# A change to a kernel

A Trainium2 kernel in raw Bass. Each change is traced through the code before it is run; then its result is given, and at the end why.

## The inputs

From the reference program:

~~~python
D_MODEL = 1024
BATCH = 1
SEQ = 512
DEPTH = 2
N_META = 16
CHUNK = 128
EPS = 1e-6
SSD_HEADS = 16
SSD_HEAD_DIM = 64
SSD_INNER = SSD_HEADS * SSD_HEAD_DIM
SSD_GROUPS = 4
SSD_STATE = 128
SSD_CONV = 4
SSD_XBC = SSD_INNER + 2 * SSD_GROUPS * SSD_STATE
RET_HEADS = 4
RET_QK_DIM = 256
RET_V_DIM = 256
RET_QK_WIDTH = RET_HEADS * RET_QK_DIM
RET_WIDTH = RET_HEADS * RET_V_DIM
SB_HEADS = 16
SB_HEAD_DIM = 64
SB_WIDTH = SB_HEADS * SB_HEAD_DIM
LRU_WIDTH = 1024
LRU_BLOCKS = 8
LRU_BLOCK = LRU_WIDTH // LRU_BLOCKS
LRU_CONV = 4
LRU_C = 8.0
FFN_DIM = 2816
FFN_CONV = 3
MIX0_IN = SSD_INNER + SSD_XBC + SSD_HEADS + 2 * RET_QK_WIDTH + 2 * RET_WIDTH
MIX0_OUT = SSD_INNER + RET_WIDTH
MIX1_IN = 3 * SB_WIDTH + 2 * LRU_WIDTH
MIX1_OUT = SB_WIDTH + LRU_WIDTH
kernel_name = 'hybrid_ssd_retention_stickbreak_rglru_block'
~~~

The reference program's inputs, by name, type and shape:

~~~text
x: float32 [1, 512, 1024]
meta_tokens: float32 [16, 1024]
l0_mix_norm: float32 [1024]
l0_w_in: float32 [1024, 7184]
l0_ssd_conv_w: float32 [4, 2048]
l0_ssd_conv_b: float32 [2048]
l0_ssd_dt_bias: float32 [16]
l0_ssd_a_log: float32 [16]
l0_ssd_d: float32 [16]
l0_ssd_norm: float32 [1024]
l0_ret_norm: float32 [1024]
l0_w_out: float32 [2048, 1024]
l0_ffn_norm: float32 [1024]
l0_ffn_w_in: float32 [1024, 5632]
l0_ffn_conv_w: float32 [3, 5632]
l0_ffn_conv_b: float32 [5632]
l0_ffn_w_out: float32 [2816, 1024]
l1_mix_norm: float32 [1024]
l1_w_in: float32 [1024, 5120]
l1_lru_conv_w: float32 [4, 1024]
l1_lru_conv_b: float32 [1024]
l1_lru_wa: float32 [8, 128, 128]
l1_lru_ba: float32 [1024]
l1_lru_wx: float32 [8, 128, 128]
l1_lru_bx: float32 [1024]
l1_lru_lambda: float32 [1024]
l1_w_out: float32 [2048, 1024]
l1_ffn_norm: float32 [1024]
l1_ffn_w_in: float32 [1024, 5632]
l1_ffn_conv_w: float32 [3, 5632]
l1_ffn_conv_b: float32 [5632]
l1_ffn_w_out: float32 [2816, 1024]
final_norm: float32 [1024]
~~~

## The kernel

This version passes the check below. Parts that the changes do not touch are left out, as marked.

~~~python
import concourse.bass as bass
from concourse import mybir
from contextlib import ExitStack
P = 128
D_MODEL, SEQ, N_META = 1024, 512, 16
T = SEQ + N_META
H2 = T // 2
KD = D_MODEL // P
EPS = 1e-6
SSD_HEADS, SSD_GROUPS, HEAD = 16, 4, 64
HPG = SSD_HEADS // SSD_GROUPS
RET_HEADS = 4
# ... lines 13 to 71 left out
def build(nc, x_h, vec_h, cst_h, dec_h, w_dt, w_ssd, w_ret, w_out0, w_fi0, w_fo0, w_l1, w_out1, w_fi1, w_fo1,
# ... lines 73 to 76 left out
    with ctx:
# ... lines 78 to 100 left out
        with scope() as mix:
# ... lines 102 to 137 left out
            with scope() as s3:
# ... lines 139 to 154 left out
                lt, lb = (sb(n, [P, T], f32, s3) for n in ("lt", "lb"))
# ... lines 156 to 170 left out
        sp_ = ctx.enter_context(nc.psum_tensor("small", [P, 4, 512], f32))
# ... lines 172 to 204 left out
        xc_done, gates_done, tri_done, la_done, lb_done, root1_done = (
            sem(n) for n in ("xc_done", "gates_done", "tri_done", "la_done", "lb_done", "root1_done"))
        z_done, l_done, spf_done, suf_done, w_done, pv_done, so_done = (
            sem(n) for n in ("z_done", "l_done", "spf_done", "suf_done", "w_done", "pv_done", "so_done"))
        tvs_done, svtok_done, tso_done, ysb_done, gu_done, gth_done, ylru_done = (
            sem(n) for n in ("tvs_done", "svtok_done", "tso_done", "ysb_done", "gu_done", "gth_done", "ylru_done"))
# ... lines 211 to 215 left out
        def _(sp):
            def unit(w, src, kt=KD):
                wait_count(sp, lo_done, w.v - 1)
                sp.dma_start(raw[w.par][:, 0:kt * P], src).then_inc(raw_in[w.par], 16)
            for c in range(KD // 2):
                sp.dma_start(hT[:, 2 * c:2 * c + 2, :], x_h[:, 2 * c:2 * c + 2, :]).then_inc(h_in[c], 16)
                if c == 0:
                    unit(At(0, 0, 0), w_dt[0])
            unit(At(0, 0, 1), w_ssd[0])
            for c in range(1, 6):
                unit(At(6, 0, W_SSD + c), w_ssd[c])
            with sp.Fori(1, SSD_GROUPS) as g:
                for c in range(6):
                    unit(At(6, g, W_SSD + c), w_ssd[6 * g + c])
            for c in range(8):
                unit(At(8, 0, W_RET + c), w_ret[c])
            with sp.Fori(1, RET_HEADS) as r:
                for c in range(8):
                    unit(At(8, r, W_RET + c), w_ret[8 * r + c])
            def stream(base, n, src, kt=KD):
                with sp.Fori(0, n // 2) as i:
                    for s in range(2):
                        unit(At(2, i, base + s), src[2 * i + s], kt)
# ... lines 239 to 241 left out
            def l1_pair(i):
                for b in range(2):
                    for c in range(5):
# ... lines 245 to 250 left out
                        unit(At(10, i, W_L1 + 5 * b + c), w_l1[10 * i + 5 * b + c])
# ... lines 252 to 262 left out
        def _(pe):
# ... lines 264 to 393 left out
                def tile(i, s, first_pair):
                    for kh in range(per):
                        gemm(At(2 * per, i, wb + per * s + kh), At(2, i, tb + s), rhs_hi, rhs_lo, k0=kh * kt, kt=kt,
                             first=kh == 0, last=kh == per - 1, ready=ready if first_pair and s == 0 else None)
                for s in range(2):
                    tile(0, s, True)
                with pe.Fori(1, KD // 2) as i:
                    for s in range(2):
                        tile(i, s, False)
            def ffn_in(wb, tb, n):
                for s in range(2):
                    hgemm(At(2, 0, wb + s), At(2, 0, tb + s), ready=(nlo_done, KD * n) if s == 0 else None,
                          after=norm_behind(n) if s == 0 else None)
                with pe.Fori(1, KF) as i:
                    for s in range(2):
                        hgemm(At(2, i, wb + s), At(2, i, tb + s))
            project(W_OUT0 + KD, T_OUT0 + KD, y_hi, y_lo, KD, (ylo_done, KD), per=1)
            ffn_in(W_FI0, T_FI0, 1)
            project(W_FO0, T_FO0, hid_hi, hid_lo, KH, (hlo_done, 0))
            def scores(n, b, e):
                rows = slice(HEAD * e, HEAD * (e + 1))
                causal([ks[b][rows, :]], [qs[b][rows, :]], None, once=True)
                for j, _, _, bk, c0, _ in (PIECES[0], *PIECES[2:]):
                    ins = pe.matmul(sp_[0:SZ[j], bk, c0:c0 + SZ[j]], ident_b[0:SZ[j], 0:SZ[j]],
                                    never[0:SZ[j], 0:SZ[j]], start=False, stop=True, skip_group_check=True)
                ins.then_inc(z_done, 1)
            def suffix(n, e):
                head = 2 * n + e
                if e == 0:
                    pe.wait_ge(svtok_done, n + 1)
                for k, (bk, c0, w, at) in enumerate(OWN_BANKS):
                    pe.wait_ge(sphi_done, 3 * head + k + 1)
                    pe.matmul(sp_[:, bk, c0:c0 + w], neg_r[:, 0, :], sp_hi[:, at:at + w], start=False, stop=True,
                              skip_group_check=True)
                pe.wait_ge(spf_done, head + 1)
                for bk, c0, w, at in OWN_BANKS:
                    pe.matmul(sp_[:, bk, c0:c0 + w], neg_r[:, 0, :], sp_lo[:, at:at + w], start=False, stop=True,
                              skip_group_check=True)
                pe.wait_ge(lathi_done, 3 * head + 3)
                for bk, c0, w, _, part in LATER_BANKS:
                    pe.matmul(sp_[:, bk, c0:c0 + w], neg_r[:, 1, :], later_hi[part][:, 0:w], start=False, stop=True,
                              skip_group_check=True)
                pe.wait_ge(latlo_done, 3 * head + 3)
                for bk, c0, w, _, part in LATER_BANKS:
                    ins = pe.matmul(sp_[:, bk, c0:c0 + w], neg_r[:, 1, :], later_lo[part][:, 0:w], start=False,
                                    stop=True, skip_group_check=True)
                ins.then_inc(suf_done, 1)
            def values(n, e):
                pe.wait_ge(w_done, 2 * n + e + 1)
                wait_count(pe, so_done, 2 * n + e)
                mix_values(wts[e], lambda j: sv_tok[0:SZ[j], j, HEAD * e:HEAD * (e + 1)],
                           lambda i: sp_[0:SZ[i], 3, HEAD * i:HEAD * (i + 1)], pv_done)
            def heads_out(n):
                pe.wait_ge(so_done, 2 * n + 2)
                for i in range(NT):
                    dst = sp_[:, 3, P * i:P * (i + 1)] if i < 4 else sp_[:, 1, 32:32 + SZ[4]]
                    ins = pe.transpose(dst, so_tok[0:SZ[i], i, :], ident[0:SZ[i], 0:SZ[i]])
                ins.then_inc(tso_done, 1)
            def gates(n, b, half_n):
                pe.wait_ge(xc_done, n + 1)
                pe.wait_ge(gw_in[b], 16 * (half_n + 1))
                for gate, (b0, b1, c1) in enumerate(((0, 1, 0), (2, 1, 16))):
                    pe.matmul(sp_[:, b0, 0:512], gw[b][:, gate * P:(gate + 1) * P], xc[:, 0:512],
                              start=True, stop=True)
                    ins = pe.matmul(sp_[:, b1, c1:c1 + 16], gw[b][:, gate * P:(gate + 1) * P], xc[:, 512:T],
                                    start=True, stop=True)
                ins.then_inc(gates_done, 1)
            def v_out(n):
                wait_count(pe, ysb_done, n)
                for i in range(4):
                    pe.transpose(sp_[:, 3, P * i:P * (i + 1)], vs[:, P * i:P * (i + 1)], ident)
                for e, (bk, c0) in enumerate(V_LAST):
                    ins = pe.matmul(sp_[0:SZ[4], bk, c0:c0 + HEAD], vs[:, 512:T], ident[:, HEAD * e:HEAD * (e + 1)],
                                    start=True, stop=True)
                ins.then_inc(tvs_done, 1)
            def l1_small(i, b, unit, k):
                n = 2 * i + b
                before = not (isinstance(n, int) and n == 0)
                if (unit, k) == (0, 3) and before:
                    values(n - 1, 1)
                if (unit, k) == (0, 7):
                    if before:
                        heads_out(n - 1)
                    gates(n, b, i)
                if (unit, k) == (1, 3):
# ... lines 479 to 487 stand in the diff
                if (unit, k) == (4, 7):
                    suffix(n, 1)
            def l1_block(i, b, ready=None):
                for c in range(5):
                    def after(k):
                        l1_small(i, b, c, k)
                    hgemm(At(10, i, W_L1 + 5 * (b + 1) + c), At(10, i, T_L1 + 5 * (b + 1) + c),
                          ready=ready if c == 0 else None, after=after)
            for c in range(5):
                hgemm(At(10, 0, W_L1 + c), At(10, 0, T_L1 + c), ready=(nlo_done, 2 * KD) if c == 0 else None,
                      after=norm_behind(2) if c == 0 else None)
            for b in range(2):
                l1_block(0, b)
            with pe.Fori(1, 3) as i:
                for b in range(2):
                    l1_block(i, b)
            l1_block(3, 0)
            l1_block(3, 1, ready=(ylo_done, 2 * KD))
            for c in range(5, 8):
                def after(k):
                    if c == 5 and k == 3:
                        values(7, 1)
                    if c == 5 and k == 7:
                        heads_out(7)
                hgemm(At(0, 0, W_OUT1 + c), At(0, 0, T_OUT1 + c), after=after)
            project(W_OUT1 + KD, T_OUT1 + KD, y_hi, y_lo, KD, (ylo_done, 3 * KD), per=1)
            ffn_in(W_FI1, T_FI1, 3)
            project(W_FO1, T_FO1, hid_hi, hid_lo, KH, (hlo_done, KF))
            sum_squares(4)
        @block.scalar
        def _(act):
            ch = Chain(act, a_seq)
            def split_hi(w, kt=KD):
                act.wait_ge(raw_in[w.par], 16 * (w.half + 1))
                wait_count(act, unit_done, w.v - 1)
                act.activation(whi[w.par][:, 0:kt * P], raw[w.par][:, 0:kt * P], ACT.Copy).then_inc(hi_done, 1)
                act.wait_ge(hi_done, w.v + 1)
            def gained(n, m):
                act.activation(hn_hi[:, m, :], hT[:, m, :], ACT.Copy, scale=pcol(NORMS[n], m)).then_inc(nhi_done, 1)
            def square(n, m, s):
                wait_count(act, acc_done, KD * n + m - 1)
                act.activation(sq[:, s, :], hT[:, m, :], ACT.Square).then_inc(sq_done, 1)
            def root(n):
                act.wait_ge(ssq_done, n + 1)
                act.activation(halves(rstd[:]), sp_[:, 0:2, 0:H2], ACT.Sqrt, scale=1.0 / D_MODEL,
                               bias=eps_col[:, 0:1]).then_inc(root_done, 1)
            act.dma_start(vec[:], vec_h).then_inc(vec_in, 16)
            act.dma_start(cst[:], cst_h[:, 0:5 * P]).then_inc(const_in, 16)
            act.wait_ge(vec_in, 16)
            for m in range(KD):
                if m % 2 == 0:
                    act.wait_ge(h_in[m // 2], 16)
                gained(0, m)
                if m == 0:
                    split_hi(At(0, 0, 0))
                square(0, m, m % 2)
            split_hi(At(0, 0, 1))
            split_hi(At(6, 0, W_SSD + 1))
            act.wait_ge(prep_done, 1)
            root(0)
            act.activation(aexp[:], pcol("ssd_alog", rows=16), ACT.Exp).then_inc(aexp_done, 1)
            split_hi(At(6, 0, W_SSD + 2))
            act.wait_ge(dtx_done, 1)
            ch.link(act.activation(dtl, dtx, ACT.Abs))
            ch.link(act.activation(dtl, dtl, ACT.Exp, scale=-1.0))
            act.activation(dtl, dtl, ACT.Ln, bias=1.0).then_inc(dtl_done, 1)
            def load_bc(g):
                src = cs_d[bass.ds(HPG * g, HPG), :].unsqueeze(0).to_broadcast([P, HPG, T])
                act.dma_start(cs_bc[:], src).then_inc(bc_in, 16)
            def ssd_silu(g):
                act.wait_ge(conv_done, 4 * (g + 1))
                act.activation(xcv[:], xcv[:], ACT.Silu)
                act.wait_ge(pair_free[(T_SSD + 4) % 2], (T_SSD + 4) // 2 + 1 + 3 * g)
                act.activation(zc[:, 0, :], zc[:, 0, :], ACT.Silu)
            def ssd_small(g, step):
                if step == 0:
                    act.wait_ge(pair_free[(T_SSD + 5) % 2], (T_SSD + 5) // 2 + 1 + 3 * g)
                    act.activation(zc[:, 1, :], zc[:, 1, :], ACT.Silu).then_inc(silu_done, 1)
                if step == 1:
                    act.wait_ge(txs_done, g + 1)
# ... lines 568 to 592 left out
                if step == 6:
                    act.wait_ge(tout_done, g + 1)
                    for c in range(2):
                        act.activation(yT[:, 2 * g + c, 0:512], sp_[:, 2 * c, :], ACT.Copy, scale=pcol("ssd_norm", 2 * g + c))
                        ins = act.activation(yT[:, 2 * g + c, 512:T], sp_[:, 2 * c + 1, 0:16], ACT.Copy,
                                             scale=pcol("ssd_norm", 2 * g + c))
# ... lines 599 to 646 left out
                    ssd_small({0: SSD_GROUPS - 2, 6: SSD_GROUPS - 1}[c], 6)
                if c == 6:
                    act.wait_ge(yout_done, SSD_GROUPS)
                    act.dma_start(rope[:], cst_h[:, 5 * P:5 * P + 2 * T].rearrange("p (a t) -> p a t", a=2))\
                       .then_inc(tab_in, 16)
                    act.dma_start(rdec[:], dec_h).then_inc(tab_in, 16)
            ret_gate(0, 0)
            def ret_stage(r):
                for c in range(8):
                    split_hi(At(8, r, W_RET + c + 1))
                    if c == 0:
                        ret_gate(r - 1, 1)
                    if c == 7:
                        ret_gate(r, 0)
                    ret_small(r - 1, c)
            ret_stage(1)
            with act.Fori(2, RET_HEADS) as r:
                ret_stage(r)
            def y_part(dst, tiles, wb):
                for k, y in enumerate(tiles):
                    act.activation(dst[:, k, :], yT[:, y, :], ACT.Copy).then_inc(yhi_done, 1)
                    if k == 3:
                        split_hi(At(0, 0, wb + 1))
            act.wait_ge(unit_done, W_OUT0)
            y_part(hn_hi, EARLY[0], W_OUT0)
            ret_gate(RET_HEADS - 1, 1)
            ret_small(RET_HEADS - 1, 1)
            for c in range(1, 8):
                split_hi(At(0, 0, W_OUT0 + c + 1))
            def project(wb, tb, kt, n, per=2, following=True):
                def tile(i, s, m, last=False):
                    if per == 1 and not last:
                        split_hi(At(2, i, wb + s + 2))
                    if per == 2 and (following or not last):
                        split_hi(At(4, i, wb + 2 * s + 2), KD if last else kt)
                    if per == 2 and not last:
                        split_hi(At(4, i, wb + 2 * s + 3), kt)
                    t = At(2, i, tb + s)
                    act.wait_ge(pair_free[t.par], t.half + 1)
                    square(n, m, s)
                    if following:
                        gained(n, m)
                for s in range(2):
                    tile(0, s, s)
                with act.Fori(1, KD // 2 - 1) as i:
                    for s in range(2):
                        tile(i, s, 2 * i + s)
                tile(KD // 2 - 1, 0, KD - 2)
                tile(KD // 2 - 1, 1, KD - 1, last=True)
            def ffn_in(wb, tb, L):
                def gate(i):
                    act.wait_ge(cg_done, KF * L + i)
                    act.activation(cg[:], cg[:], ACT.Silu).then_inc(sg_done, 1)
                def hid(i):
                    act.wait_ge(hidf_done, KF * L + i)
                    act.activation(hid_hi[:, i - 1, :], hidf[:], ACT.Copy).then_inc(hhi_done, 1)
                split_hi(At(2, 0, wb + 2))
                def pair(i, kt=KD):
                    split_hi(At(2, i, wb + 1))
                    gate(i)
                    split_hi(At(2, i, wb + 2), kt)
                    hid(i)
                pair(1)
                with act.Fori(2, KF - 1) as i:
                    pair(i)
                pair(KF - 1, KH)
                split_hi(At(2, KF, wb + 1), KH)
                gate(KF)
                hid(KF)
            act.wait_ge(yret_done, RET_HEADS)
            y_part(y_hi, LATE[0], W_OUT0 + KD)
            project(W_OUT0 + KD, T_OUT0 + KD, KD, 1, per=1)
            split_hi(At(2, 0, W_FI0 + 1))
            root(1)
            ffn_in(W_FI0, T_FI0, 0)
            project(W_FO0, T_FO0, KH, 2)
            split_hi(At(10, 0, W_L1 + 1))
            root(2)
            act.wait_ge(spl_done, 1)
            ch.link(act.activation(nspt[:], pcol("lru_lam", 0, 8), ACT.Abs))
# ... lines 727 to 733 stand in the diff
                    ins = act.activation(lbuf[:, at:at + w], sp_[:, b, 0:w], ACT.Abs)
# ... lines 735 to 741 stand in the diff
                for k, (b, w, at) in enumerate(reversed(BANKS)):
                    act.wait_ge(sum_done, 3 * (2 * n + e) + k + 1)
                    if b == 2:
                        act.activation(sp_hi[0:SZ[4], FULL:CAUSAL], spb[0:SZ[4], FULL:CAUSAL], ACT.Copy)
                    act.activation(sp_hi[:, at:at + w], spb[:, at:at + w], ACT.Copy).then_inc(sphi_done, 1)
                act.wait_ge(later_done, 2 * n + e + 1)
                for _, _, w, at, part in LATER_BANKS:
                    act.activation(later_hi[part][:, 0:w], later[:, at:at + w], ACT.Copy).then_inc(lathi_done, 1)
            def load_exp():
                act.activation(idle_a[:, 0:1], eps_col[:], ACT.Exp)
            def weigh(n, e):
                act.wait_ge(suf_done, 2 * n + e + 1)
                wait_count(act, pv_done, 2 * n + e - 1)
                for b, w, at in BANKS:
                    act.activation(wts[e][:, at:at + w], sp_[:, b, 0:w], ACT.Exp)
                act.activation(wts[e][0:SZ[4], FULL:CAUSAL], sp_[0:SZ[4], 2, 416:432], ACT.Exp).then_inc(w_done, 1)
            def l1_gates(n):
                act.wait_ge(gates_done, n + 1)
                wait_count(act, ylru_done, n)
                for dst, gate, (b0, b1, c1) in ((tr, 0, (0, 1, 0)), (ti, 1, (2, 1, 16))):
                    act.activation(dst[:, 0:512], sp_[:, b0, 0:512], ACT.Tanh, scale=0.5, bias=hb_col(gate, n))
                    ins = act.activation(dst[:, 512:T], sp_[:, b1, c1:c1 + 16], ACT.Tanh, scale=0.5,
                                         bias=hb_col(gate, n))
                ins.then_inc(tri_done, 1)
                act.wait_ge(tri_done, n + 1)
                act.activation(lt[:], tr, ACT.Tanh, scale=nsp_col(n), bias=nsp_col(n))
                act.activation(la, tr, ACT.Exp, scale=nsp_col(n), bias=nsp_col(n)).then_inc(la_done, 1)
                act.wait_ge(gu_done, n + 1)
                act.activation(ge, ge, ACT.Tanh, scale=GELU_C).then_inc(gth_done, 1)
            def l1_v(n):
# ... lines 772 to 778 stand in the diff
                ins.then_inc(svtok_done, 1)
            def l1_heads_out(n, following=True):
                act.wait_ge(tso_done, n + 1)
                act.activation(yT[:, n, 0:512], sp_[:, 3, :], ACT.Copy)
                if following:
                    act.wait_ge(gates_done, n + 2)
                act.activation(yT[:, n, 512:T], sp_[:, 1, 32:48], ACT.Copy).then_inc(ysb_done, 1)
            def hb_col(gate, n):
                return hb[:, gate, bass.ds(n, 1)]
            def nsp_col(n):
# ... lines 789 to 794 stand in the diff
                    split_hi(At(10, i, W_L1 + 5 * (b + 1) + c))
                before = not (isinstance(n, int) and n == 0)
                if before:
                    weigh(n - 1, 1)
                if early:
                    act.wait_ge(unit_done, W_OUT1)
                    y_part(hn_hi, EARLY[1], W_OUT1)
# ... lines 802 to 818 stand in the diff
            with act.Fori(1, 3) as i:
                ch.enter(i, 1, 8)
                for b in range(2):
                    l1_block(i, b)
            ch.leave(1, 3)
            l1_block(3, 0)
# ... lines 825 to 830 stand in the diff
            act.wait_ge(ysb_done, 8)
            act.wait_ge(ylru_done, 8)
            y_part(y_hi, LATE[1], W_OUT1 + KD)
            project(W_OUT1 + KD, T_OUT1 + KD, KD, 3, per=1)
            split_hi(At(2, 0, W_FI1 + 1))
            root(3)
            ffn_in(W_FI1, T_FI1, 1)
            project(W_FO1, T_FO1, KH, 4, following=False)
            root(4)
        @block.vector
        def _(ve):
            ch = Chain(ve, v_seq)
            def split_lo(w, kt=KD):
                ve.wait_ge(hi_done, w.v + 1)
                n = slice(0, kt * P)
                ve.tensor_tensor(wlo[w.par][:, n], raw[w.par][:, n], whi[w.par][:, n].bitcast(f32),
                                 ALU.subtract).then_inc(lo_done, 1)
                ve.wait_ge(lo_done, w.v + 1)
            def gained(n, m):
                ve.wait_ge(nhi_done, KD * n + m + 1)
                ve.scalar_tensor_tensor(hn_lo[:, m, :], hT[:, m, :], pcol(NORMS[n], m), hn_hi[:, m, :].bitcast(f32),
                                        ALU.mult, ALU.subtract).then_inc(nlo_done, 1)
            def add_squares(n, m, s, first=False):
                ve.wait_ge(sq_done, KD * n + m + 1)
                if first:
                    wait_count(ve, ssq_done, n)
                    ve.tensor_copy(acc[:], sq[:, s, :]).then_inc(acc_done, 1)
                else:
                    ve.wait_ge(acc_done, KD * n + m)
                    ve.tensor_tensor(acc[:], acc[:], sq[:, s, :], ALU.add).then_inc(acc_done, 1)
            def invert(n):
                ve.wait_ge(root_done, n + 1)
                ve.reciprocal(rstd[:], rstd[:]).then_inc(rstd_done, 1)
                ve.wait_ge(rstd_done, n + 1)
            def evacuate(w, t, dst, scale=None):
                ve.wait_ge(unit_done, w.v + 1)
                if scale is None:
                    ins = ve.tensor_tensor(dst, gout(t.par), halves(rstd[:]), ALU.mult)
                else:
                    ins = ve.scalar_tensor_tensor(dst, gout(t.par), scale, halves(rstd[:]), ALU.mult, ALU.mult)
                ins.then_inc(pair_free[t.par], 1)
            def conv(dst, src, taps, w0, b0, link, done):
                link(ve.tensor_scalar(dst, src[:, taps - 1:taps - 1 + T], w0(taps - 1), b0, ALU.mult, ALU.add))
                for k in range(taps - 2, -1, -1):
                    ins = ve.scalar_tensor_tensor(dst, src[:, k:k + T], w0(k), dst, ALU.mult, ALU.add)
                    if k:
                        link(ins)
                ins.then_inc(done, 1)
            for s in range(2):
                ve.memset(ub[:, s, 0:3], 0.0)
            ve.memset(neg_half[:], -0.5)
            ve.memset(one_row, 1.0)
            ve.memset(eps_col[:], EPS).then_inc(prep_done, 1)
            ve.wait_ge(vec_in, 16)
            for m in range(KD):
                if m % 2 == 0:
                    ve.wait_ge(h_in[m // 2], 16)
                gained(0, m)
                if m == 0:
                    split_lo(At(0, 0, 0))
                add_squares(0, m, m % 2, first=m == 0)
            split_lo(At(0, 0, 1))
            ve.wait_ge(const_in, 16)
            ve.tensor_copy(ident_b[:], ident)
            ve.tensor_copy(never[:], cst[:, 4 * P:5 * P])
            ve.tensor_copy(neg_r[:], cst[:, 2 * P:4 * P].rearrange("p (a c) -> p a c", a=2))
            split_lo(At(6, 0, W_SSD + 1))
            invert(0)
            ve.wait_ge(unit_done, 1)
            ve.tensor_tensor(halves(dtx), gp[0][0:16, :, 0:H2], halves(rstd[0:16, :]),
                             ALU.mult).then_inc(pair_free[0], 1)
            ve.wait_ge(pair_free[0], 1)
            ve.tensor_scalar(dtx, dtx, pcol("ssd_dtb", rows=16), None, ALU.add).then_inc(dtx_done, 1)
            def ssd_tile(g, c):
                w, t = At(6, g, W_SSD + c), At(6, g, T_SSD + c)
                if c >= 4:
                    wait_count(ve, tz_done, g)
                    evacuate(w, t, halves(zc[:, c - 4, :]))
                    return
                wait_count(ve, conv_done, 4 * g + c - 1)
# ... lines 911 to 1140 left out
                def tile(i, s, m, last=False):
                    if per == 1 and not last:
                        split_lo(At(2, i, wb + s + 2))
                    if per == 2 and (following or not last):
                        split_lo(At(4, i, wb + 2 * s + 2), KD if last else kt)
                    if per == 2 and not last:
                        split_lo(At(4, i, wb + 2 * s + 3), kt)
                    add_tile(At(2 * per, i, wb + per * s + per - 1), At(2, i, tb + s), m)
                    add_squares(n, m, s, first=isinstance(m, int) and m == 0)
                    if following:
                        gained(n, m)
# ... lines 1152 to 1218 left out
            def soft(n, e):
                first = 3 * (2 * n + e)
                def add(k):
                    b, w, at = BANKS[2 - k]
                    ve.scalar_tensor_tensor(spb[:, at:at + w], sp_[:, b, 0:w], 0.0, lbuf[:, at:at + w], ALU.max,
                                            ALU.add).then_inc(sum_done, 1)
                ve.wait_ge(l_done, first + 1)
                ve.scalar_tensor_tensor(spb[0:SZ[4], FULL:CAUSAL], sp_[0:SZ[4], 2, 416:432], 0.0,
                                        lbuf[0:SZ[4], FULL:CAUSAL], ALU.max, ALU.add)
                add(0)
                ve.wait_ge(sum_done, first + 1)
                ch.link(ve.tensor_copy(later[:, LATER3:LATER], spb[:, FULL:CAUSAL]))
                ch.link(ve.tensor_tensor(later[:, LATER2:LATER2 + WJ[3]], spb[:, OFF[3]:OFF[3] + WJ[3]],
                                         later[:, LATER3 - P:LATER], ALU.add))
                ch.link(ve.tensor_tensor(later[:, LATER1:LATER1 + WJ[2]], spb[:, OFF[2]:OFF[2] + WJ[2]],
                                         later[:, LATER2 - P:LATER2 + WJ[3]], ALU.add))
                ve.wait_ge(l_done, first + 2)
                add(1)
                ve.wait_ge(sum_done, first + 2)
                ve.tensor_tensor(later[:, 0:WJ[1]], spb[:, OFF[1]:OFF[1] + WJ[1]],
                                 later[:, LATER1 - P:LATER1 + WJ[2]], ALU.add).then_inc(later_done, 1)
                ve.wait_ge(l_done, first + 3)
                add(2)
                for k, (_, _, w, at) in enumerate(OWN_BANKS):
                    ve.wait_ge(sphi_done, first + k + 1)
                    ins = ve.tensor_tensor(sp_lo[:, at:at + w], spb[:, at:at + w], sp_hi[:, at:at + w].bitcast(f32),
                                           ALU.subtract)
                ins.then_inc(spf_done, 1)
                for k, (_, _, w, at, part) in enumerate(LATER_BANKS):
                    ve.wait_ge(lathi_done, first + k + 1)
                    ve.tensor_tensor(later_lo[part][:, 0:w], later[:, at:at + w], later_hi[part][:, 0:w].bitcast(f32),
                                     ALU.subtract).then_inc(latlo_done, 1)
            def take_head(n, e):
                ve.wait_ge(pv_done, 2 * n + e + 1)
                if e == 0:
                    wait_count(ve, tso_done, n)
                c = slice(HEAD * e, HEAD * (e + 1))
                ve.tensor_copy(so_tok[:, 0:4, c], sp_[:, 3, 0:256].rearrange("p (i d) -> p i d", d=HEAD))
                ve.tensor_copy(so_tok[0:SZ[4], 4, c], sp_[0:SZ[4], 3, 256:320]).then_inc(so_done, 1)
            def l1_tile(i, b, c):
                n = 2 * i + b
                w, t = At(10, i, W_L1 + 5 * b + c), At(10, i, T_L1 + 5 * b + c)
                if c < 2:
                    wait_count(ve, z_done, 2 * n - 2)
                if c == 2:
                    wait_count(ve, tvs_done, n)
                if c == 4:
                    wait_count(ve, xc_done, n)
                dst = (qs[b % 2][:], ks[b % 2][:], vs, gt, ubx[:, 3:3 + T])[c]
                evacuate(w, t, halves(dst), SB_SCALE if c == 0 else None)
            def lru_in(i, b):
                n = 2 * i + b
                t = At(10, i, T_L1 + 5 * b + 4)
                ve.wait_ge(pair_free[t.par], t.half + 1)
                wait_count(ve, gates_done, n)
                conv(xc, ubx, 4, lambda k: pcol("lru_cw", 4 * n + k), pcol("lru_cb", n), ch.link, xc_done)
            def gelu_in(n):
                wait_count(ve, ylru_done, n)
                ch.link(ve.tensor_tensor(ge, gt, gt, ALU.mult))
                ch.link(ve.tensor_scalar(ge, ge, 0.044715, 1.0, ALU.mult, ALU.add))
                ve.tensor_tensor(ge, ge, gt, ALU.mult).then_inc(gu_done, 1)
            def lru_var(n):
                ve.wait_ge(la_done, n + 1)
                ve.scalar_tensor_tensor(ti, ti, 1.0, xc, ALU.add, ALU.mult)
                ch.link(ve.tensor_scalar(lb[:], lt[:], -1.0, 1.0, ALU.mult, ALU.add))
                ch.link(ve.reciprocal(lb[:], lb[:]))
                ch.link(ve.scalar_tensor_tensor(lb[:], lt[:], -2.0, lb[:], ALU.mult, ALU.mult))
                ve.tensor_scalar(lb[:], lb[:], 0.0, None, ALU.max).then_inc(lb_done, 1)
            def gelu_out(n):
                ve.wait_ge(gth_done, n + 1)
                ch.link(ve.scalar_tensor_tensor(ge, ge, 1.0, gt, ALU.add, ALU.mult))
            def lru_out(n):
                ve.wait_ge(root1_done, n + 1)
                ch.link(ve.tensor_tensor(lb[:], lb[:], ti, ALU.mult))
                ch.link(ve.tensor_tensor_scan(tr, la, lb[:], 0.0, ALU.mult, ALU.add))
                ve.scalar_tensor_tensor(yT[:, 8 + n, :], ge, 0.5, tr, ALU.mult, ALU.mult).then_inc(ylru_done, 1)
            for c in range(4):
                if c > 0:
                    split_lo(At(10, 0, W_L1 + c + 1))
                l1_tile(0, 0, c)
            split_lo(At(10, 0, W_L1 + 5))
            def l1_block(i, b, early=False):
                n = 2 * i + b
                def split(c):
                    split_lo(At(10, i, W_L1 + 5 * (b + 1) + c))
                def tile(c):
                    if early:
                        add_tile(At(0, 0, W_OUT1 + c), At(0, 0, T_OUT1 + c), c)
                    else:
                        l1_tile(i, b + 1, c)
                l1_tile(i, b, 4)
                if early:
                    y_part(hn_hi, hn_lo, EARLY[1], W_OUT1, 2 * KD)
                    lru_in(i, b)
                else:
                    lru_in(i, b)
                    split(1)
                if not (isinstance(n, int) and n == 0):
                    take_head(n - 1, 1)
                    lru_out(n - 1)
                gelu_in(n)
                split(2)
                tile(0)
# ... lines 1322 to 1335 stand in the diff
                ch.enter(i, 1, 34)
                for b in range(2):
                    l1_block(i, b)
            ch.leave(1, 3)
            l1_block(3, 0)
            l1_block(3, 1, early=True)
            add_tile(At(0, 0, W_OUT1 + 4), At(0, 0, T_OUT1 + 4), 4)
            take_head(7, 1)
            split_lo(At(0, 0, W_OUT1 + 6))
            lru_out(7)
            for c in (5, 6):
                add_tile(At(0, 0, W_OUT1 + c), At(0, 0, T_OUT1 + c), c)
                split_lo(At(0, 0, W_OUT1 + c + 2))
            add_tile(At(0, 0, W_OUT1 + 7), At(0, 0, T_OUT1 + 7), 7)
            y_part(y_hi, y_lo, LATE[1], W_OUT1 + KD, 3 * KD)
            project(W_OUT1 + KD, T_OUT1 + KD, KD, 3, per=1)
            split_lo(At(2, 0, W_FI1 + 1))
            invert(3)
            ffn_in(W_FI1, T_FI1, 1)
            project(W_FO1, T_FO1, KH, 4, following=False)
            invert(4)
            for m in range(KD):
                ve.scalar_tensor_tensor(yT[:, m, :], hT[:, m, :], pcol("final", m), rstd[:], ALU.mult,
                                        ALU.mult).then_inc(final_done, 1)
        @block.gpsimd
        def _(po):
            ch = Chain(po, g_seq)
            def await_count(sem_, n, k=0):
                po.wait_ge(sem_, n)
                po.tensor_tensor(idle_g[:, k:k + 1], eps_col[:], eps_col[:], ALU.mult)
            def mask(buf, done):
                for j in range(NT):
                    blk = buf[0:SZ[j], OFF[j]:OFF[j] + SZ[j]]
                    ins = po.affine_select(out=blk, in_=blk, compare_op=ALU.is_ge, fill=0.0, base=0,
                                           pattern=[[1, SZ[j]]], channel_multiplier=-1)
                ins.then_inc(done, 1)
            po.wait_ge(prep_done, 1)
            with po.Fori(0, SSD_GROUPS) as g:
                ch.enter(g, 0, 1)
                for h in range(HPG):
                    await_count(e_done, HPG * g + h + 1, h)
                    mask(dec[h % 2], es_done)
                await_count(ysq_done, g + 1, 4)
                po.tensor_scalar(rs_tok[:, 0:4], ssq_tok[:, 0:4], 1.0 / 256, EPS, ALU.mult, ALU.add)
                ch.link(po.tensor_scalar(rs_tok[0:SZ[4], 4:5], ssq_tok[0:SZ[4], 4:5], 1.0 / 256, EPS, ALU.mult, ALU.add))
                po.tensor_tensor(rs_tok[:, 0:4], rs_tok[:, 0:4], neg_half[:, 0:4], ALU.pow)
                po.tensor_tensor(rs_tok[0:SZ[4], 4:5], rs_tok[0:SZ[4], 4:5], neg_half[0:SZ[4], 4:5],
                                 ALU.pow).then_inc(yrs_done, 1)
            ch.leave(0, SSD_GROUPS)
            po.wait_ge(prep_done, 2)
            with po.Fori(0, RET_HEADS) as r:
                ch.enter(r, 0, 1)
                await_count(mv_done, r + 1, 5)
                po.tensor_scalar(ret_rs[:, 0:4], mv[:, 0:4, 1], 1.0, EPS, ALU.mult, ALU.add)
                ch.link(po.tensor_scalar(ret_rs[0:SZ[4], 4:5], mv[0:SZ[4], 4:5, 1], 1.0, EPS, ALU.mult, ALU.add))
                po.tensor_tensor(ret_rs[:, 0:4], ret_rs[:, 0:4], ret_nh[:, 0:4], ALU.pow)
                po.tensor_tensor(ret_rs[0:SZ[4], 4:5], ret_rs[0:SZ[4], 4:5], ret_nh[0:SZ[4], 4:5],
                                 ALU.pow).then_inc(rrs_done, 1)
            ch.leave(0, RET_HEADS)
def kernel(**inputs):
    import numpy as np
    import concourse.bacc as bacc
    from concourse.bass_utils import run_bass_kernel_spmd as run
    a = {k: np.asarray(v) for k, v in inputs.items()}
    def units(w, cols, kts):
        res = []
        for c in cols:
            k0 = 0
            for kt in kts:
                blk = w[k0 * P:(k0 + kt) * P, c:c + P]
                res.append(blk.reshape(kt, P, P).transpose(1, 0, 2).reshape(P, kt * P))
                k0 += kt
        return np.ascontiguousarray(np.stack(res))
    def per_channel(v):
        v = v.reshape(-1, v.shape[-1])
        return v.reshape(v.shape[0], -1, P).transpose(2, 1, 0).reshape(P, -1)
    def rows(v):
        res = np.zeros((P, 1), np.float32)
        res[:v.size, 0] = v
        return res
# ... lines 1416 to 1468 left out
~~~

## The check

Each version is built for the chip and then run in the instruction-level simulator with its race detector on. The run must end, and the outputs must be finite and agree with the reference within bounds. A version can fail by a data race, a semaphore race, a deadlock, NaN or inf, wrong values, a read of memory that it has not written, or a refusal by the build. The simulator fills memory that was never written with NaN and refuses most reads of bytes that still belong to an earlier tile.

## Change 1, to the kernel above

~~~diff
--- before.py
+++ after.py
@@ -479,9 +479,9 @@
                     pe.wait_ge(tri_done, n + 1)
                     v_out(n)
                     scores(n, b, 0)
-                if (unit, k) == (3, 0):
+                if (unit, k) == (3, 1):
                     suffix(n, 0)
-                if (unit, k) == (3, 3):
+                if (unit, k) == (3, 4):
                     pe.wait_ge(w_done, 2 * n + 1)
                     scores(n, b, 1)
                     values(n, 0)
@@ -727,7 +727,7 @@
             ch.link(act.activation(nspt[:], nspt[:], ACT.Exp, scale=-1.0))
             act.activation(nspt[:], nspt[:], ACT.Ln, bias=1.0).then_inc(spl_ln, 1)
             act.wait_ge(spl_done, 2)
-            def soft(n, e, split_between):
+            def soft(n, e, between):
                 act.wait_ge(z_done, 2 * n + e + 1)
                 act.activation(lbuf[0:SZ[4], FULL:CAUSAL], sp_[0:SZ[4], 2, 416:432], ACT.Abs)
                 for b, w, at in reversed(BANKS):
@@ -735,7 +735,7 @@
                 ch.link(ins)
                 act.activation(lbuf[0:SZ[4], FULL:CAUSAL], lbuf[0:SZ[4], FULL:CAUSAL], ACT.Exp, scale=-1.0)
                 ch.link(act.activation(lbuf[:, 0:FULL], lbuf[:, 0:FULL], ACT.Exp, scale=-1.0))
-                split_between()
+                between()
                 act.activation(lbuf[0:SZ[4], FULL:CAUSAL], lbuf[0:SZ[4], FULL:CAUSAL], ACT.Ln, bias=1.0)
                 for b, w, at in reversed(BANKS):
                     act.activation(lbuf[:, at:at + w], lbuf[:, at:at + w], ACT.Ln, bias=1.0).then_inc(l_done, 1)
@@ -772,7 +772,7 @@
                 act.wait_ge(tvs_done, n + 1)
                 wait_count(act, pv_done, 2 * n)
                 act.activation(sv_tok[:, 0:4, :], sp_[:, 3, :].rearrange("p (i c) -> p i c", c=P), ACT.Copy)
-                act.wait_ge(z_done, 2 * n + 1)
+            def l1_v_last(n):
                 for e, (bk, c0) in enumerate(V_LAST):
                     ins = act.activation(sv_tok[0:SZ[4], 4, HEAD * e:HEAD * (e + 1)], sp_[0:SZ[4], bk, c0:c0 + HEAD],
                                          ACT.Copy)
@@ -789,6 +789,10 @@
                 return nsp[:, bass.ds(n, 1)]
             for c in range(1, 5):
                 split_hi(At(10, 0, W_L1 + c + 1))
+            def lru_root(n):
+                act.wait_ge(lb_done, n + 1)
+                act.activation(lb[:], lb[:], ACT.Sqrt, scale=0.25).then_inc(root1_done, 1)
+                load_exp()
             def l1_block(i, b, early=False):
                 n = 2 * i + b
                 def split(c):
@@ -802,17 +806,17 @@
                 else:
                     split(1)
                 if before:
+                    lru_root(n - 1)
                     l1_heads_out(n - 1)
                 l1_gates(n)
                 split(2)
                 l1_v(n)
-                soft(n, 0, lambda: split(3))
-                split(4)
+                soft(n, 0, lambda: (l1_v_last(n), split(3)))
                 load_exp()
                 weigh(n, 0)
-                soft(n, 1, lambda: split(5))
-                act.wait_ge(lb_done, n + 1)
-                act.activation(lb[:], lb[:], ACT.Sqrt, scale=0.25).then_inc(root1_done, 1)
+                split(4)
+                soft(n, 1, lambda: None)
+                split(5)
                 load_exp()
             for b in range(2):
                 l1_block(0, b)
@@ -825,6 +829,7 @@
             l1_block(3, 1, early=True)
             weigh(7, 1)
             split_hi(At(0, 0, W_OUT1 + 6))
+            lru_root(7)
             l1_heads_out(7, following=False)
             split_hi(At(0, 0, W_OUT1 + 7))
             split_hi(At(0, 0, W_OUT1 + 8))
@@ -1322,14 +1327,14 @@
                 split(3)
                 tile(1)
                 soft(n, 0)
+                lru_var(n)
                 split(4)
-                lru_var(n)
                 tile(2)
                 gelu_out(n)
                 take_head(n, 0)
+                soft(n, 1)
+                tile(3)
                 split(5)
-                tile(3)
-                soft(n, 1)
             for b in range(2):
                 l1_block(0, b)
             with ve.Fori(1, 3) as i:
~~~

### Trace

1. The hunks, in diff order.
 - PE `l1_small`: `suffix(n, 0)` moves from (3, 0) to (3, 1); the group `wait_ge(w_done, 2n+1)`, `scores(n, b, 1)`, `values(n, 0)` moves from (3, 3) to (3, 4). `sp_` banks 0 to 3.
 - ACT `soft`: the parameter is renamed and called as `between()`.
 - ACT `l1_v`: loses `wait_ge(z_done, 2n+1)`; the V_LAST copies become `l1_v_last`, with `svtok_done`.
 - ACT: new `lru_root(n)`: waits `lb_done`, Sqrt on `lb`, increments `root1_done`, then `load_exp`.
 - ACT `l1_block`: `lru_root(n - 1)` before `l1_heads_out(n - 1)`; `l1_v_last` inside `soft(n, 0)`; `split(4)` after `weigh(n, 0)`; `split(5)` after `soft(n, 1)`; the old root at the block's end goes.
 - ACT tail: `lru_root(7)`.
 - DVE `l1_block`: `lru_var(n)` before `split(4)`; `soft(n, 1)`, `tile(3)`, `split(5)` in that order.

2. Is the removed `z_done` wait still met before the V_LAST reads? `l1_v_last` runs only from `between()`, and `soft(n, 0)` opens with `act.wait_ge(z_done, 2 * n + e + 1)`, which is 2n+1. ACT is a strict FIFO by the Trainium skill's page on TensorE, so PE's `scores(n, b, 0)` writes have finished before the copies. `v_out` precedes `scores` at (1, 3), as before, so the same bytes are read after the same event.

3. Can another engine touch those banks during the later copies? DVE's `soft(n, 0)` starts at `l_done` first+1, raised by a Ln after `between()`. PE's next write to banks 0 to 2 is `suffix(n, 0)`, which first does `pe.wait_ge(svtok_done, n + 1)`, raised by the last V_LAST copy. The bank-by-quadrant collision of the PSUM page therefore has no partner here. The old bytes of `sv_tok` are protected by `wait_count(act, pv_done, 2 * n)` in `l1_v`, earlier on ACT.

4. Does the later `svtok_done` close a cycle? `suffix(n, 0)` sits in unit 3, which needs `split(3)`, and ACT issues that right after `l1_v_last`. Inside `soft`, before them ACT needs only `z_done` 2n+1 from unit 1 and its own Abs and Exp links. `split(3)` waits for unit 1's completion. No wait points back at unit 3.

5. Does `split(4)` behind `weigh(n, 0)` hang? For n=0: `weigh(0, 0)` needs `suf_done` 1 from (3, 1). That suffix needs `sphi_done` 3, `spf_done` 1, `lathi_done` 3 and `latlo_done` 3. ACT and DVE produce these in `soft(0, 0)`; DVE reaches it after `split(3)` and `tile(1)`, neither needing unit 4. Then `w_done` 1 releases (3, 4). ACT does `split(4)`, whose unit wait is for unit 2, already finished. DVE, after `lru_var(0)`, meets `hi_done` and does `split(4)`, so unit 4 can run. `lru_var` waits for `la_done` 1, issued in `l1_gates(0)` before.

6. Head 1 under the new order: ACT `soft(n, 1)` waits `z_done` 2n+2 from (3, 4), whose `w_done` 2n+1 came from `weigh(n, 0)`. DVE does `tile(2)` (unit 2 done), `gelu_out`, `take_head(n, 0)` (`pv_done` 2n+1 from (3, 4)), `soft(n, 1)`. The two softs trade `l_done`, `sum_done`, `sphi_done`, `later_done` and `lathi_done` without a gemm in between. PE meanwhile is in unit 4, whose accumulator parity was released by `tile(2)`. `suffix(n, 1)` at (4, 7) waits on things those softs produce. `tile(3)` then needs unit 3, finished after (3, 4); it frees the pair for the next unit 0. `split(5)` on both engines follows; its unit wait is unit 3. No cycle in this part.

7. Buffers reused by head 1: ACT's Abs overwrites `lbuf` after `z_done` 2n+2, hence after `suf_done` 2n+1 and after DVE's last `sum_done` of head 0. `sp_hi` and `later_hi` are free after `suf_done`. DVE's `tile(3)` writes `gt`, last read by `gelu_out(n)`, earlier on DVE; `lru_out` does not read it. `scores(n, b, 1)` overwrites banks that ACT's Exp read before `w_done`.

8. Moved root, block n: DVE does `lru_in`, `split(1)`, `take_head(n-1, 1)`, `lru_out(n-1)`, the last waiting for `root1_done` n. ACT does `weigh(n-1, 1)`, `split(1)`, `lru_root(n-1)`. `lb_done` n was raised by `lru_var(n-1)` in the previous block. `weigh` gives `w_done` 2n, PE gives `values(n-1, 1)` at (0, 3), `take_head` follows. `l1_heads_out(n-1)` then needs `tso_done` n and `gates_done` n+1 from (0, 7), which depend on `so_done` 2n and `xc_done` n+1, both already reachable. `l1_gates(n)` waits `ylru_done` n, from `lru_out(n-1)`, whose `root1_done` was issued earlier on ACT. So no hang.

9. Is `lb` overwritten between? `lru_var(n-1)` writes it, ACT roots it after `lb_done`, `lru_out(n-1)` uses it after `root1_done`, and `lru_var(n)` comes later on DVE with a link and `ylru_done` passed through `l1_gates` to `la_done`. `lt` is rewritten only in `l1_gates(n)` after `ylru_done` n. The Sqrt operands are SBUF on ACT, legal, and `scale=0.25` is unchanged.

10. Trips: n=0 skips `lru_root` by `before`; n=1 to 7 give roots 0 to 6; the tail gives 7, eight in all. In the early block (n=7) `y_part` comes before `lru_root(6)`. Could it need tile 14? DVE's own `y_part` already stood before `lru_out(6)`, so EARLY[1] did not depend on it; the list itself is left out.

11. Tail: PE's unit W_OUT1+5 reaches `values(7, 1)` after `weigh(7, 1)`. DVE does `take_head(7, 1)`, `split_lo` of unit 6, `lru_out(7)`; ACT does `split_hi` of unit 6, then `lru_root(7)`, then waits `tso_done` 8, which needs only `so_done` 16. It drains.

12. Chain counts: ACT has two links in each `soft`, 4 per block and 8 per trip, matching `ch.enter(i, 1, 8)`; `lru_root` adds none. DVE's calls are only reordered, so 34 stays. Callbacks at k 1 and 4 fall within the eight k steps; `hgemm` itself is left out, while 3 and 7 are already used through the same `after`.

13. Weighing: no fault was met. The riskiest new access is the V_LAST read in `between()`, closed by `act.wait_ge(z_done, 2 * n + e + 1)` before it and `pe.wait_ge(svtok_done, n + 1)` after it. The forecast is that the version passes.

Verdict before the run: it passes the check (chance of passing: 88 in 100).

### Result

The version passed the check. It also gave the right result on a Trainium2 chip.

## Why change 1 passed

A near version failed with a data race:

~~~text
PsumBankConflict: PSUM bank conflict (core 0): DVE READ(small) and the earlier Activation READ(small) both use PSUM bank 6, partitions 0-31, and nothing orders them: the earlier instruction is Activation instruction #417 and engine DVE is only synchronized with Activation instructions through #413.
Prior Instruction I-9449 : ACT Activation out=[dt.float32@sv_tok_set+576:[[640, 16], [1, 64]]] in=[dt.float32@small_set+1456:[[2048, 16], [1, 64]], 0, 1, 0] func=ActivationFunctionType.Copy  update:S[svtok_done]++1
[cut]
~~~

From that version to this one:

~~~diff
--- before.py
+++ after.py
@@ -728,5 +728,5 @@
             act.activation(nspt[:], nspt[:], ACT.Ln, bias=1.0).then_inc(spl_ln, 1)
             act.wait_ge(spl_done, 2)
-            def soft(n, e, between, behind):
+            def soft(n, e, between):
                 act.wait_ge(z_done, 2 * n + e + 1)
                 act.activation(lbuf[0:SZ[4], FULL:CAUSAL], sp_[0:SZ[4], 2, 416:432], ACT.Abs)
@@ -740,5 +740,4 @@
                 for b, w, at in reversed(BANKS):
                     act.activation(lbuf[:, at:at + w], lbuf[:, at:at + w], ACT.Ln, bias=1.0).then_inc(l_done, 1)
-                behind()
                 for k, (b, w, at) in enumerate(reversed(BANKS)):
                     act.wait_ge(sum_done, 3 * (2 * n + e) + k + 1)
@@ -813,9 +812,9 @@
                 split(2)
                 l1_v(n)
-                soft(n, 0, lambda: split(3), lambda: l1_v_last(n))
+                soft(n, 0, lambda: (l1_v_last(n), split(3)))
                 load_exp()
                 weigh(n, 0)
                 split(4)
-                soft(n, 1, lambda: None, lambda: None)
+                soft(n, 1, lambda: None)
                 split(5)
                 load_exp()
~~~

The weakest place is the V_LAST read on ACT, now inside `soft(n, 0)`. The V_LAST columns share a bank with data that DVE's `soft` also reads from `sp_`.

Before the change, the copies stood in `l1_v`, ahead of every Ln. In this version `between()` still runs them before the Lns that carry `.then_inc(l_done, 1)`. DVE opens with `ve.wait_ge(l_done, first + 1)`, so its first read of `sp_` follows a Ln queued behind both copies. The Trainium skill's page on TensorE calls ACT strict FIFO. On the other side, `act.wait_ge(z_done, 2 * n + e + 1)` precedes the copies, and PE's `suffix` waits for `svtok_done`.

The near version called `behind()` after the Lns. The message's ACT read at `small_set+1456` is column 432 of `sp_` bank 2, beside the 416:432 that DVE reads first. Output offset 576 marks the e = 1 copy. DVE was synchronized only through #413, likely the first Ln that raises `l_done`, while the copy is #417. The message names bank 6, so `small` likely starts at bank 4.

The deciding rule comes from the message and the skill's PSUM page: two engines' accesses to one bank and quadrant need an order, even read against read. What the near version does on a chip is not run.

The trace in hindsight. Step 3 decided it: DVE's `soft(n, 0)` starts at a count of `l_done` raised by a Ln after `between()`, and the near version breaks exactly that order. Recounted: ACT has 2 links per `soft`, 8 per loop trip. DVE has 3 + 2 + 3 + 3 + 1 + 3 + 2 = 17 per block, 34 per trip. Roots 0 to 6 run in the blocks and root 7 in the tail. Step 10 inferred EARLY[1] from DVE's order, since the list is left out, and step 12 relied on the unseen `hgemm`. The pass settles for the simulator the doubts about `split(4)`, `split(5)` and the moved root; the chip run gave the right result.

To carry over. When a PSUM read on one engine moves past instructions whose increments release another engine, check that it still precedes the increment that lets the other engine access the same bank and quadrant, even if both only read.
